# A change to a kernel

A Trainium2 kernel in raw Bass. Each change is traced through the code before it is run; then its result is given, and at the end why.

## The inputs

From the reference program:

~~~python
D_MODEL = 1024
BATCH = 1
SEQ = 128
DEPTH = 2
DEC_BATCH = 1
DEC_SEQ = 512
PAST_LEN = 128
GRID_W = 64
HEAD_DIM = 64
N_HEADS = D_MODEL // HEAD_DIM
H_RET = N_HEADS // 2
H_NA = N_HEADS - H_RET
RET_DK = HEAD_DIM
RET_DV = HEAD_DIM
RET_CHUNK = 128
WIN_R = 8
WIN_C = 16
NA_QB = 16
NA_KBW = NA_QB + WIN_C
NA_NCB = GRID_W // NA_QB
MLA_HEADS = N_HEADS
MLA_Q_LORA = 384
MLA_KV_LORA = 256
MLA_NOPE = 64
MLA_ROPE = 32
MLA_V = 64
MLA_SCALE = (MLA_NOPE + MLA_ROPE) ** -0.5
ROPE_BASE = 10000.0
D_FF = 4 * D_MODEL
Q_BLOCK = 128
N_A_LAYERS = (DEPTH + 1) // 2
N_C_LAYERS = DEPTH // 2
EPS = 1e-6
NEG_INF = -1e30
AC_IN = 2 * H_RET * RET_DK + 2 * H_RET * RET_DV + 3 * H_NA * HEAD_DIM
AC_OUT = H_RET * RET_DV + H_NA * HEAD_DIM
C_IN = MLA_Q_LORA + MLA_KV_LORA + MLA_ROPE
kernel_name = 'hybrid_retention_na_mla_flow_step'
~~~

The reference program's inputs, by name, type and shape:

~~~text
x_prompt: float32 [1, 128, 1024]
x_sample: float32 [1, 512, 1024]
state_ret_fwd: float32 [1, 1, 8, 64, 64]
state_ret_bwd: float32 [1, 1, 8, 64, 64]
cache_na_k: float32 [1, 1, 8, 128, 64]
cache_na_v: float32 [1, 1, 8, 128, 64]
cache_mla_ckv: float32 [1, 1, 128, 256]
cache_mla_kpe: float32 [1, 1, 128, 32]
c: float32 [1, 1024]
c_ctx: float32 [1024]
w_ada: float32 [2, 1024, 6144]
b_ada: float32 [2, 6144]
norm_gains: float32 [2, 4, 1024]
w_mlp_in: float32 [2, 1024, 4096]
w_mlp_out: float32 [2, 4096, 1024]
w_in_ac: float32 [1, 1024, 3584]
w_out_ac: float32 [1, 1024, 1024]
ret_decay_fwd: float32 [1, 8]
ret_decay_bwd: float32 [1, 8]
na_rpb: float32 [1, 8, 15, 31]
w_in_c: float32 [1, 1024, 672]
mla_q_norm: float32 [1, 384]
mla_kv_norm: float32 [1, 256]
w_uq: float32 [1, 384, 1536]
w_uk: float32 [1, 256, 1024]
w_uv: float32 [1, 256, 1024]
w_out_c: float32 [1, 1024, 1024]
~~~

## The kernel

This version passes the check below. Parts that the changes do not touch are left out, as marked.

~~~python
from contextlib import ExitStack
import concourse.bass as bass
from concourse import mybir
F32 = mybir.dt.float32
F32R = mybir.dt.float32r
ALU = mybir.AluOpType
ACT = mybir.ActivationFunctionType
AX = mybir.AxisListType
P = 128
D = 1024
KD = D // P
TL, TC = 512, 128
T = TL + TC
NP = 128
HALF = T // 2
ROWS, GRID_W = 8, 64
BLK = P // ROWS
NB = TL // P
HD = 64
NH = 8
NH_MLA = 16
KW = 32
NKEY = KW * ROWS
RPB_R, RPB_C = 15, 31
KQ, KKV = 3, 2
ROPE = 32
# ... lines 27 to 30 left out
MLA_SCALE = 96 ** -0.5
LN2 = 0.6931471805599453
LOWEST = -3.0e38
STAGE = 4
PIECE = 1024
# ... lines 36 to 38 left out
NORMS = (("in0", 0), ("y0a", KD), ("in0m", KD), ("y0m", KD), ("in1", KD), ("cq", KQ), ("ckv", KKV),
         ("y1a", KD), ("in1m", KD), ("y1m", KD))
STAGES = (("ac", 20, "units", "a"), ("rv", 4, "values", ""), ("nv", 4, "values", ""), ("out0", 8, "sweeps", "a"),
          ("up00", 8, "half0", "a"), ("down00", 8, "half0", "a"), ("up00b", 8, "half1", "a"),
# ... lines 43 to 49 stand in the diff
          ("down11", 8, "units", "d"), ("up12", 8, "units", "a"), ("down12", 8, "units", "d"),
          ("up13", 8, "units", "a"), ("down13", 8, "sweeps", "d"))
TILES = {name: n for name, n, _, _ in STAGES}
KIND = {name: kind for name, _, kind, _ in STAGES}
KEEP = {"out0": 8, "down03": 8, "in_c": 5, "out1": 8, "down13": 5}
SECOND = {"out0": (2, 3, 4, 5, 6, 7, 0, 1), "down03": (2, 3, 4, 5, 6, 7, 0, 1), "in_c": (3, 4, 5, 1, 0, 2),
          "out1": (2, 3, 4, 5, 6, 7, 0, 1), "down13": (3, 4, 5, 6, 7, 2, 1, 0)}
# ... lines 57 to 62 stand in the diff
        out[row[0]] = at
        at += row[1]
    out["end"] = at
# ... lines 66 to 104 left out
def split_plan():
    slots, before, after = [], [], []
    free, last = {}, -1
    for name, k in PIECES:
        for j in range(k):
            n = PIECE_AT[name] + j
            wide = name in WIDE and (j >= 2 or name not in ENTRY)
# ... lines 112 to 143 left out
PIECE_AT = first_of(PIECES)
UNIT_AT = first_of(UNITS)
# ... lines 146 to 149 left out
WIDE = ("out0", "up00", "down00", "down03", "in_c", "out1", "up10", "down10", "down13")
ENTRY = ("out0", "down03", "out1", "down13")
SLOT, BEFORE, SPLIT_AFTER = split_plan()
BY_HAND = tuple(range(PIECE_AT["out0"] + 2)) + (PIECE_AT["out1"], PIECE_AT["out1"] + 1) \
    + tuple(PIECE_AT["in_c"] + j for j in range(3, 7))
EVAC = evacuations()
ADA = {}
MOD_NO = {"in0": 0, "in0m": 1, "in1": 2, "in1m": 3}
AFFINE_NO = {"in0": 0, "in0m": 1, "in1m": 2}
PAIRS = NH // 2
# ... lines 160 to 165 stand in the diff
ADA_START = 1
GRP = 512
SLAB_K = 4
# ... lines 169 to 171 left out
GROUPS = tuple((0, j) for j in range(4, 12)) + tuple((1, j) for j in range(12))
# ... lines 173 to 175 left out
V_BANKS = (4, 3, 5, 6, 7)
# ... lines 177 to 187 left out
    for at, (name, u) in enumerate(units):
# ... lines 189 to 198 left out
def build(nc, i, o):
    top = ExitStack()
    with top:
        def sem(name):
            return top.enter_context(nc.semaphore(name))
        def sb(name, shape, dt=F32, stack=top):
            return stack.enter_context(nc.sbuf_tensor(name, shape, dt))
        def lay(offset, *rows):
            with ExitStack() as s:
                if offset:
                    sb(f"pad{len(pads)}", [P, offset * 256], stack=s)
                    pads.append(offset)
                return [sb(name, shape, dt, s) for name, shape, dt in rows]
        pads = []
        ps = top.enter_context(nc.psum_tensor("ps", [P, 8, 512], F32))
# ... lines 214 to 219 left out
        def pair(g, rows=slice(0, P)):
            b = first_bank(g)
            return ps[rows, b:b + 2, 0:HALF]
        def single(g, rows=slice(0, P)):
# ... lines 224 to 226 left out
        def two(ap):
            return ap.rearrange("p (n c) -> p n c", n=2)
        xT = sb("xT", [P, KD, T])
        ident = sb("ident", [P, P])
# ... lines 231 to 243 left out
        nt = sb("nt", [P, 2, T])
        stage = sb("stage", [P, STAGE, PIECE])
# ... lines 246 to 265 left out
        bias, mask, pA, pTA, kpast, vpast, nvs, smA, gnr = lay(
# ... lines 267 to 270 left out
        [dpos] = lay(105, ("dpos", [P, 1024], F32))
        [dback] = lay(128, ("dback", [P, 1024], F32))
        [nkt] = lay(134, ("nkt", [P, NH, HD], F32))
        s32 = [sq[:, 0, 0:384], sq[:, 1, 0:384], nt[:, 0, 0:384], nt[:, 1, 0:384]]
        hM_hi, hM_lo, r32, s2, h2_hi, h2_lo, yT = lay(
            0, ("hM_hi", [P, KD, T], F32R), ("hM_lo", [P, KD, T], F32R), ("r32", [P, 2, T], F32), ("s2", [P, 2, T], F32),
            ("h2_hi", [P, CH, T], F32R), ("h2_lo", [P, CH, T], F32R), ("yT", [P, KD, T], F32))
        qm, km, vm, ck_hi, ck_lo = lay(
# ... lines 279 to 284 stand in the diff
        [tokc] = lay(126, ("tokc", [P, 288], F32))
        cq_hi, cq_lo = lay(88, ("cq_hi", [P, KQ, T], F32R), ("cq_lo", [P, KQ, T], F32R))
        wx_hi, wx_lo = lay(110, ("wx_hi", [P, EXTRA, PIECE], F32R), ("wx_lo", [P, EXTRA, PIECE], F32R))
        w3_hi, w3_lo = lay(8, ("w3_hi", [P, 2, PIECE], F32R), ("w3_lo", [P, 2, PIECE], F32R))
        wm_hi, wm_lo = lay(0, ("wm_hi", [P, 5, PIECE], F32R), ("wm_lo", [P, 5, PIECE], F32R))
        pT, qB = lay(112, ("pT", [P, P_RING, TL], F32), ("qB", [P, 2, 2, TL], F32))
        side = [SLOT[PIECE_AT["uv"] + e] for e in range(2)]
# ... lines 292 to 295 left out
        part_a = [nt[:, 1, 0:TL], rstd[:, 0:TL]]
# ... lines 297 to 301 left out
        const_in, rows_in, x_in = sem("const_in"), sem("rows_in"), sem("x_in")
# ... lines 303 to 306 left out
        w_in = [sem(f"w_in{n}") for n in range(STAGE)]
        ret_in, na_in, na_bias_in, mla_in = sem("ret_in"), sem("na_in"), sem("na_bias_in"), sem("mla_in")
# ... lines 309 to 311 left out
        w_hi_done, w_lo_done = sem("w_hi_done"), sem("w_lo_done")
        unit_done, act_evac, dve_evac = sem("unit_done"), sem("act_evac"), sem("dve_evac")
# ... lines 314 to 338 left out
        h2_hi_done, h2_lo_done = sem("h2_hi_done"), sem("h2_lo_done")
        cn_full, cn_hi, cn_lo = sem("cn_full"), sem("cn_hi"), sem("cn_lo")
# ... lines 341 to 347 stand in the diff
        m_s, m_e, m_pv, m_sum, m_out, sum_a, sum_b = [
            sem(n) for n in ("m_s", "m_e", "m_pv", "m_sum", "m_out", "sum_a", "sum_b")]
        y_t, y_out, gy_done, xN_first, xN_done = [sem(n) for n in ("y_t", "y_out", "gy_done", "xN_first", "xN_done")]
        class Chain:
            def __init__(self, engine, name):
                self.engine, self.sem, self.n, self.at = engine, sem(name), 0, 0
            def link(self, instruction):
                self.n += 1
                instruction.then_inc(self.sem, 1)
                self.engine.wait_ge(self.sem, self.at + self.n)
        w_ac = i["w_in_ac"][0].rearrange("(k p) m -> p k m", p=P)
        mats = {
# ... lines 360 to 370 left out
        def piece_source(name, j):
# ... lines 372 to 375 left out
                c = RV_COL if name == "rv" else NV_COL
                return w_ac[:, 2 * j:2 * j + 2, c:c + 512]
# ... lines 378 to 385 stand in the diff
            if name.startswith("up"):
                layer, c = int(name[2]), int(name[3])
# ... lines 388 to 391 left out
            return mats[name][:, :, P * j:P * (j + 1)]
# ... lines 393 to 404 left out
                    if name == "in_c" and IN_C[piece_tile(name, n - PIECE_AT[name])] == 5:
# ... lines 406 to 408 left out
        def piece_done(n):
            name, j = piece_used(n)
            if name == "unit":
                return unit_done, j + 1
            return (vm_done, 6 * (j + 1)) if name == "uv" else (v_done, j + 1 + 4 * (name == "nv"))
# ... lines 414 to 418 left out
        def lo_place(n):
            s = SLOT[n]
# ... lines 421 to 431 stand in the diff
            nc.scalar.activation(hi_place(n)[:, 0:width], stage[:, n % STAGE, 0:width], ACT.Copy)\
                .then_inc(w_hi_done, 1)
        def dve_split(dve, n):
            if n >= PIECE_AT["end"]:
# ... lines 436 to 438 left out
            nc.vector.tensor_tensor(lo_place(n)[:, 0:width], stage[:, n % STAGE, 0:width],
                                    hi_place(n)[:, 0:width].bitcast(F32), ALU.subtract).then_inc(w_lo_done, 1)
        def split_after(g):
            return [n for n in range(PIECE_AT["end"]) if SPLIT_AFTER[n] == g and n not in BY_HAND]
        def slab_place(m):
# ... lines 444 to 449 stand in the diff
        def result_parts(k, s, y):
            first, w = 40 * s, 24 if s else 40
# ... lines 452 to 455 left out
        spare = stage[:, 2:4, :].rearrange("p n c -> p (n c)")
        gn_square = [spare[:, T * m:T * (m + 1)] for m in range(PAIRS - 1)] + [rstd[:]]
        def back_place(h):
            return two(dback[:]) if h >= 3 else sq[:, :, 0:512]
# ... lines 460 to 463 left out
        def _(sp):
            def load_piece(name, j):
                n = PIECE_AT[name] + j
                src = piece_source(name, j)
                if n >= STAGE:
# ... lines 469 to 474 stand in the diff
            def load_slab(m):
                layer, group = GROUPS[m // SLABS]
# ... lines 477 to 479 left out
                src = i["w_ada"][layer].rearrange("(k p) m -> p k m", p=P)
                sp.dma_start(slab_place(m), src[:, k:k + SLAB_K, GRP * group:GRP * (group + 1)])\
                    .then_inc(slab_in[m % 2], 16)
            def load_mlp(layer):
                ops, _ = ADA[layer]
                for name, _ in mlp_stages(layer):
                    for j in range(dict(PIECES)[name]):
                        load_piece(name, j)
                        n, count = ops.get((name, j), (0, 0)) if j < 8 else (0, 0)
                        for o in range(n, n + count):
                            if o % (2 * SLAB_K) == 0:
                                if o == OPS * (G_MLP0 if layer else G_AC):
                                    sp.wait_ge(unit_done, UNIT_AT[f"down{layer}0"] + 8)
                                load_slab(o // (2 * SLAB_K))
            def table_rows():
                rpb = i["na_rpb"][0]
                at = rpb[:, ROWS - 1:ROWS, 0:1]
                src = bass.AP(at.tensor, at.offset, [[RPB_R * RPB_C, NH], [-RPB_C, ROWS], [1, ROWS * RPB_C]])
                sp.dma_start(rpb_rows[:], src).then_inc(rpb_in, 16)
            sp.dma_start(ident[:], i["c_ident"]).then_inc(const_in, 16)
# ... lines 500 to 561 left out
            for j in range(STAGE):
                load_piece("in_c", j)
            for j in range(STAGE, dict(PIECES)["in_c"] - 1):
                load_piece("in_c", j)
            sp.wait_ge(unit_done, UNIT_AT["in_c"])
            sp.wait_ge(ada_acc, OPS * G_MLP0)
# ... lines 568 to 577 stand in the diff
            load_pieces("uv")
            load_pieces("out1")
            load_mlp(1)
            for a, b in ((0, 4), (4, 7), (7, 8)):
                sp.wait_ge(y_out, b)
                cols = slice(P * a, P * b)
# ... lines 584 to 588 left out
        def _(pe):
            mm = nc.tensor.matmul
            def free_pair(g):
# ... lines 592 to 594 left out
                if g >= back:
                    a, d = EVAC[g - back]
                    if a:
                        pe.wait_ge(act_evac, a)
                    if d:
                        pe.wait_ge(dve_evac, d)
            def unit(name, u, k_tiles, m, x_hi, x_lo, ready=None, base=0, wide=None, beside=None, part=None):
                wide = wide or m
                g, n, (_, only) = UNIT_AT[name] + u, PIECE_AT[name] + unit_piece(name, u), unit_tile(name, u)
                halves = (0, 1) if only is None and part is None else (only if part is None else part,)
                pe.wait_ge(w_lo_done, n + 1)
                free_pair(g)
                hi, lo = [w[:, 0:k_tiles * wide].rearrange("p (k m) -> p k m", k=k_tiles)[:, :, base:base + m]
                          for w in (hi_place(n), lo_place(n))]
                for j, k in enumerate(range(k_tiles)):
                    if beside and j in beside:
                        beside[j]()
                    if ready:
                        ready(k, j)
                    for s in halves:
                        out = ps[0:m, first_bank(g) + (s if only is None else 0), 0:HALF]
                        xh, xl = [(x[k] if isinstance(x, list) else x[:, k, :])[:, half(s)] for x in (x_hi, x_lo)]
                        mm(out, lo[:, k], xh, start=j == 0, stop=False)
                        mm(out, hi[:, k], xl, start=False, stop=False)
                        last = mm(out, hi[:, k], xh, start=False, stop=j == k_tiles - 1)
                if part != 0:
                    last.then_inc(unit_done, 1)
            def unit_pair(name, u, k_tiles, m, x_hi, x_lo, ready):
                n = [PIECE_AT[name] + unit_piece(name, u + e) for e in range(2)]
                pe.wait_ge(w_lo_done, max(n) + 1)
                for e in range(2):
                    free_pair(UNIT_AT[name] + u + e)
                for k in range(k_tiles):
                    ready(k, k)
                    for e in range(2):
# ... lines 630 to 637 left out
                        if k == k_tiles - 1:
                            last.then_inc(unit_done, 1)
            def units_beside(units, part, beside=None):
                pe.wait_ge(w_lo_done, units[-1] + 1)
# ... lines 642 to 644 left out
                for k, at_once in steps:
# ... lines 646 to 648 left out
                    for g in at_once:
# ... lines 650 to 654 left out
                        if part and k == KD - 1:
                            last.then_inc(unit_done, 1)
# ... lines 657 to 712 left out
            def spread_rows(s):
# ... lines 714 to 717 left out
                for b in range(NB):
                    to = out[:, 0:ROWS * (cols.stop - cols.start)].rearrange("p (c r) -> p r c", r=ROWS)[:, 2 * b:2 * b + 2, :]
# ... lines 720 to 778 left out
            def ret_scores(m, kt):
                if m or kt > 1:
                    pe.wait_ge(sd_done, NB * m + kt - 1)
                for e in range(2):
                    rows = slice(64 * e, 64 * e + 64)
# ... lines 784 to 786 left out
            def ret_context(m):
                if m:
                    pe.wait_ge(ret_out, m)
                for e in range(2):
                    rows = slice(64 * e, 64 * e + 64)
# ... lines 792 to 800 left out
            def ret_end(m):
                pe.wait_ge(qe_done, m + 1)
                pe.wait_ge(state_done, 1)
                for s in range(2):
                    for e in range(2):
                        rows = slice(64 * e, 64 * e + 64)
# ... lines 807 to 855 left out
            def na_scores(t):
# ... lines 857 to 859 left out
                for e in range(2):
                    rows, out = slice(64 * e, 64 * e + 64), ps[:, 2 * (t % 2) + e, :]
# ... lines 862 to 866 left out
                if b < NB:
                    for e in range(2):
                        rows, out = slice(64 * e, 64 * e + 64), ps[:, 2 * (t % 2) + e, :]
# ... lines 870 to 932 left out
            def project_out(layer):
                name = f"out{layer}"
                def ready(k, j):
# ... lines 936 to 942 left out
            def mlp(layer):
                y_name, x_name = f"y{layer}a", f"in{layer}m"
                base = 40 * layer
                for name, c in mlp_stages(layer):
                    s = unit_tile(name, 0)[1] if c == 0 else None
                    for u in range(16 if c == NCH - 1 and name[0] == "d" else 8):
# ... lines 949 to 952 left out
                        else:
                            def ready(k, j):
                                pe.wait_ge(h2_lo_done, base + k + 1)
# ... lines 956 to 974 left out
            def past_keys():
                pe.wait_ge(mla_in, 16 * 3)
                for k in range(KKV):
                    nc.tensor.transpose(ps[:, 6, P * k:P * (k + 1)], pastc[:, P * k:P * (k + 1)], ident[:])
                nc.tensor.transpose(ps[0:ROPE, 7, 0:P], pastc[:, 256:288], ident[:]).then_inc(pc_t, 1)
# ... lines 980 to 989 left out
            for u in (0, 1, 2, 3, 4, 5, 8, 9, 10, 11):
                j, s = unit_tile("in_c", u)
                if u == 8:
                    past_keys()
                    unit_pair("in_c", 6, KD, P, hM_hi, hM_lo, h_ready("in1", 1))
# ... lines 995 to 1013 stand in the diff
                free_pair(g)
                for k in range(KKV):
                    c = 512 * k + P * (m % 4)
                    wh, wl = [w[:, c:c + P] for w in (hi_place(n), lo_place(n))]
                    for s in range(2):
# ... lines 1019 to 1022 left out
                        last = mm(out, wh, xh, start=False, stop=k == KKV - 1)
                last.then_inc(unit_done, 1)
            pe.wait_ge(tok_out, 1)
# ... lines 1026 to 1034 left out
            def rough_scores(p, e, b):
# ... lines 1036 to 1041 left out
                mm(ps[:, 1, 0:NP], q, k_hi[e][:, TL:T], start=True, stop=True).then_inc(a_s, 1)
            for j in range(12):
                s, b = j // 6, j % 6
                n = PIECE_AT["uv"] + s
                pe.wait_ge(w_lo_done, n + 1)
                if j == 2:
                    pe.wait_ge(act_evac, EVAC[UNIT_AT["uk"] + 7][0])
# ... lines 1049 to 1121 left out
            def values(p, ki):
# ... lines 1123 to 1185 left out
        def _(act):
            chain = Chain(act, "act_chain")
            f = nc.scalar.activation
            def square(name, s, k, src):
# ... lines 1190 to 1194 left out
                dst = sq[:, k % 2, half(s)] if k else rstd[:, half(s)]
# ... lines 1196 to 1242 left out
            def split(name, u):
                for n in split_after(UNIT_AT[name] + u):
                    act_split(act, n)
            act.wait_ge(rows_out, 1)
            f(cexp[:], vecT[:, ROW_C:ROW_C + 16], ACT.Exp, scale=-1.0).then_inc(c_exp, 1)
            def token_squares(b):
                dst = (sq, nt)[b % 2][:].rearrange("p n t -> p (n t)")[:, 0:D]
# ... lines 1250 to 1276 left out
            for j in range(20):
# ... lines 1278 to 1280 left out
                dst, scale = ((oT, 1.0), (kT, HD ** -0.5), (gate, 1.0), (oT[:, 4:KD], HD ** -0.5), (kn, 1.0))[j // 4]
# ... lines 1282 to 1425 left out
            def project_out(layer):
                name, y_name, x_name = f"out{layer}", f"y{layer}a", f"in{layer}m"
                for u in range(16):
# ... lines 1429 to 1432 left out
                    act.wait_ge(unit_done, g + 1)
                    square(y_name, s, u % 8, single(g))
                    f(yT[:, j, half(s)], single(g), ACT.Copy).then_inc(act_evac, 1)
# ... lines 1436 to 1444 left out
            def mlp(layer):
                y_name, x_name, v = f"y{layer}a", f"in{layer}m", 40 * layer
                for name, c in mlp_stages(layer):
                    early = c == 0 and unit_tile(name, 0)[1] == 0
                    for u in range(16 if c == NCH - 1 and name[0] == "d" else 8):
# ... lines 1450 to 1466 left out
                        elif c == 0:
                            g, (j, s) = UNIT_AT[name] + u, unit_tile(name, u)
                            act.wait_ge(unit_done, g + 1)
                            f(yT[:, j, half(s)], single(g), ACT.Copy).then_inc(act_evac, 1)
# ... lines 1471 to 1482 left out
            def past_copies():
# ... lines 1484 to 1486 left out
                act.wait_ge(km_zero, 3)
                f(kmas[64:96, TL:TL + NP], ps[0:ROPE, 7, 0:P], ACT.Copy).then_inc(pc_out, 1)
            def latents(u):
                g, (j, s) = UNIT_AT["in_c"] + u, unit_tile("in_c", u)
                j = IN_C[j]
                m = 64 if j == 5 else P
                act.wait_ge(unit_done, g + 1)
                f(cT[0:m, j, half(s)], single(g, slice(0, m)), ACT.Copy).then_inc(act_evac, 1)
                if j < KQ:
                    act.wait_ge(act_evac, EVAC[g][0])
                    square("cq", s, (u - 3) % 3, cT[:, j, half(s)])
                elif u >= 9 and j != 5:
                    act.wait_ge(act_evac, EVAC[g][0])
                    square("ckv", 1, u - 9, cT[:, j, half(1)])
            def query_high(s):
                for k in range(KQ):
                    act.wait_ge(cn_full, KQ * s + k + 1)
                    f(cq_hi[:, k, half(s)], nt[:, k % 2, half(s)], ACT.Copy).then_inc(cn_hi, 1)
# ... lines 1505 to 1529 left out
            split("in_c", 8)
            query_high(0)
            square_root("cq", 1, KQ * P)
            latents(9)
            for k in range(KKV):
                square("ckv", 0, k, cT[:, KQ + k, half(0)])
            split("in_c", 9)
            query_high(1)
            latents(10)
            split("in_c", 10)
            latents(11)
            split("in_c", 11)
            square_root("ckv", 0, KKV * P)
# ... lines 1543 to 1566 stand in the diff
                split("uk", m)
                act.wait_ge(unit_done, g + 1)
                for s in range(2):
                    src = ps[64 * s:64 * s + 64, first_bank(g):first_bank(g) + 2, 0:384]
                    last = f(km[0:64, 2 * m + s, :].rearrange("p (n c) -> p n c", n=2), src, ACT.Copy)
                last.then_inc(act_evac, 1)
            def rounded_sides(e):
                act.wait_ge(vm_done, 6 * (e + 1))
                plain, turned = km[64:96, 0, TL:T], km[64:96, 0, 0:TL]
                f(k_hi[e][64:96, 0:TL], turned, ACT.Copy)
                f(k_hi[e][64:96, TL:T], plain, ACT.Copy, scale=0.0)
                f(k_hi[e][96:P, 0:TL], turned, ACT.Copy, scale=0.0)
                f(k_hi[e][96:P, TL:T], plain, ACT.Copy)
            def rounded_head(p, e):
# ... lines 1581 to 1584 left out
                f(q_hi[e], qm[:, h, 0:TL], ACT.Copy).then_inc(hh_done, 1)
            def plain_query(p, e):
# ... lines 1587 to 1589 left out
                f(qB[64:96, p % 2, e, :], qm[96:P, h, 0:TL], ACT.Copy).then_inc(qb_pe, 1)
            def context_row(g):
                act.wait_ge(c_t, g + 1)
                f(qm[96:97, 4 * g:4 * g + 4, TL:T], ps[96:97, 4 + g % 3, :].rearrange("p (h c) -> p h c", h=4), ACT.Copy)                    .then_inc(c_row, 1)
# ... lines 1594 to 1614 left out
            def pair_high(p):
                act.wait_ge(m_out, p + 3)
                f(o_hi[p], qm[:, 2 * p, :], ACT.Copy).then_inc(o_hi_done, 1)
            act.wait_ge(kmas_done, NH_MLA)
            rounded_sides(0)
            rounded_head(0, 0)
            f(ident_r, ident[:], ACT.Copy).then_inc(pe_rows, 1)
# ... lines 1622 to 1637 left out
            for p in range(MLA_PAIRS):
                for i in range(10):
# ... lines 1640 to 1648 left out
                    if p == MLA_PAIRS - 1 and i == 3:
                        act.wait_ge(r_t, NH_MLA)
# ... lines 1651 to 1656 left out
            for k in range(KD):
                act.wait_ge(y_t, k + 1)
                src = ps[:, 2 * (k % 2):2 * (k % 2) + 2, :].rearrange("p n c -> p (n c)")[:, 0:T]
                f(ytok[:, :, P * k:P * (k + 1)], src.rearrange("p (b f) -> p b f", b=5), ACT.Copy).then_inc(y_out, 1)
        @block.vector
        def _(dve):
            chain = Chain(dve, "dve_chain")
            link = chain.link
# ... lines 1665 to 1778 left out
            def turned_out(j):
                b, g = j // 2, j % 2
                dve.wait_ge(x_t, j + 1)
                src, tiles = ps[:, 4 + (j if j < 8 else j + 2) % 4, :], slice(4 * g, 4 * g + 4)
                if b < NB:
                    dst = xT[:, tiles, 0:TL].rearrange("p k (c r) -> p k r c", r=ROWS)[:, :, 2 * b:2 * b + 2, :]
# ... lines 1785 to 1835 left out
            def decay_end():
# ... lines 1837 to 1847 left out
                for e in range(2):
                    rows = slice(64 * e, 64 * e + 64)
# ... lines 1850 to 1876 left out
            def centred(dst, src, mean):
                src, dst = [x.rearrange("p (h d) -> p h d", d=HD) for x in (src, dst)]
# ... lines 1879 to 1914 left out
            for b in range(5):
                src = ps[:, V_BANKS[b], :]
# ... lines 1917 to 1956 left out
            def na_rowmin(t, e):
# ... lines 1958 to 1962 left out
                add = bm[:, n % 2, e, :] if b < NB else bm[:, 0, 0, NKEY:NKEY + NP]
# ... lines 1964 to 2002 left out
            def split(name, u):
                for n in split_after(UNIT_AT[name] + u):
                    dve_split(dve, n)
# ... lines 2006 to 2022 left out
            def project_out(layer):
                name = f"out{layer}"
                y, x = (f"y{layer}a", layer, G1, 2 * layer), f"in{layer}m"
                for u in range(16):
                    if u == 8:
                        dve.wait_ge(act_evac, EVAC[UNIT_AT[name] + 7][0])
# ... lines 2029 to 2031 left out
            def mlp(layer):
# ... lines 2033 to 2035 left out
                for name, c in mlp_stages(layer):
                    early = c == 0 and unit_tile(name, 0)[1] == 0
                    for u in range(16 if c == NCH - 1 and name[0] == "d" else 8):
                        if early and name[0] == "u" and u == 0:
                            dve.wait_ge(act_evac, EVAC[UNIT_AT[f"out{layer}"] + 15][0])
# ... lines 2041 to 2054 left out
                        if name[0] == "d" and c:
                            dve.wait_ge(unit_done, g + 1)
# ... lines 2057 to 2060 left out
                            tt(y_, y_, p_, ALU.add).then_inc(dve_evac, 1)
# ... lines 2062 to 2071 left out
                        if name[0] == "u":
                            if s != 0:
                                dve.wait_ge(act_evac, EVAC[g][0])
# ... lines 2075 to 2082 left out
            def query_full(s, k):
# ... lines 2084 to 2086 left out
                ts(nt[:, k % 2, half(s)], nt[:, k % 2, half(s)], vecT[:, ROW_QN + k:ROW_QN + k + 1], None, ALU.mult)\
                    .then_inc(cn_full, 1)
            def query_low(s, k):
                dve.wait_ge(cn_hi, KQ * s + k + 1)
                tt(cq_lo[:, k, half(s)], nt[:, k % 2, half(s)], cq_hi[:, k, half(s)].bitcast(F32), ALU.subtract)\
                    .then_inc(cn_lo, 1)
                dve.wait_ge(cn_lo, KQ * s + k + 1)
            def add_square(name, s, k):
                dve.wait_ge(sq_done[s], NORM_AT[name] + k + 1)
                dve.wait_ge(added[s], ADD_AT[name] + k - 1)
                tt(rstd[:, half(s)], rstd[:, half(s)], sq[:, k % 2, half(s)], ALU.add).then_inc(added[s], 1)
# ... lines 2098 to 2131 left out
            def key_latents(k):
                for s in range(2):
                    dve.wait_ge(rstd_done[s], NORM_NO["ckv"] + 1)
                dve.wait_ge(cn_lo, 2 * KQ)
                dve.wait_ge(pc_out, 1)
                for s in range(2):
                    last = tt(nt[:, k, half(s)], cT[:, KQ + k, half(s)], spread("ckv", s), ALU.mult)
                link(last)
                gain = vecT[:, ROW_KVN + k:ROW_KVN + k + 1]
                ts(ckn[:, k, 0:TL], nt[:, k, 0:TL], gain, None, ALU.mult)
# ... lines 2142 to 2163 stand in the diff
                dve.wait_ge(c_s, g + 1)
                if g == 0:
                    dve.wait_ge(vm_done, 6)
# ... lines 2167 to 2169 left out
            def latent_peak(p, j):
                dve.wait_ge(a_s, 8 * p + j + 1)
                if p >= 2 and j == 0:
                    dve.wait_ge(r_t, 2 * (p - 1))
                src = ps[:, 0:2, :].rearrange("p n c -> p (n c)")[:, 0:T]
                nc.vector.tensor_reduce(peak[p % 2][:, 96 + j:97 + j], src, AX.X, ALU.max, negate=True).then_inc(a_max, 1)
# ... lines 2176 to 2182 stand in the diff
                    context_peaks(j - 7)
                if j >= 8:
                    latent_peak(0, j - 8)
            def late_sums(p, e):
# ... lines 2187 to 2190 left out
                tt(part_b[e], pT[:, n % P_RING, :], pT[:, (n + 2) % P_RING, :], ALU.add).then_inc(sum_b, 1)
                dve.wait_ge(sum_a, 4 * p + 2 + e + 1)
                dve.wait_ge(sum_b, 4 * p + 2 * e + 1)
                tt(part_b[e], part_b[e], part_a[e], ALU.add).then_inc(sum_b, 1)
# ... lines 2195 to 2204 left out
            def pair_scaled(p):
                tt(qm[:, 2 * p, 0:TL], ps[:, 4 + (p + 1) % 2, :], inv, ALU.mult).then_inc(m_out, 1)
# ... lines 2207 to 2248 left out
        def _(pool):
# ... lines 2250 to 2257 left out
            def add_square(name, s, k):
# ... lines 2259 to 2263 left out
                sub(rstd[:, half(s)], rstd[:, half(s)], sq[:, k % 2, half(s)], ALU.add).then_inc(added[s], 1)
            def decay_product(h):
                pool.wait_ge(d_exp, h + 1)
                sub(two(dmat[:, h % 4, :]), two(dmat[:, h % 4, :]), back_place(h), ALU.mult).then_inc(d_prod, 1)
                pool.wait_ge(d_prod, h - 2)
                diagonal = two(dmat[:, h % 4, :])[:, :, 384:512]
                sub(diagonal, diagonal, ident[:, None, :].to_broadcast([P, 2, P]), ALU.add).then_inc(d_used, 1)
# ... lines 2271 to 2276 left out
            nc.gpsimd.memset(bm[:, :, :, NKEY:NKEY + NP], 0.0).then_inc(bias_zero, 1)
# ... lines 2278 to 2287 left out
            for n in range(3 * PAIRS):
# ... lines 2289 to 2291 left out
                for e in range(2):
                    u = (16, 8, 0)[i3]
                    sub(bm[:, n % 2, e, 0:NKEY].rearrange("p (c r) -> p c r", r=ROWS),
                        bias_window(2 * m + e, u),
                        mask[:, (0, 1, 3)[i3], :].rearrange("p (c r) -> p c r", r=ROWS), ALU.add).then_inc(bm_done, 1)
# ... lines 2297 to 2301 left out
            def sweeps(y_name, x_name):
# ... lines 2303 to 2309 left out
            sweeps("y0a", "in0m")
            second_half("in0m")
            sweeps("y0m", "in1")
            pool.wait_ge(ada_acc, OPS * G_MLP0)
            pool.wait_ge(ada_red, G_MLP0 // 2)
            pool.wait_ge(unit_done, UNIT_AT["in_c"])
# ... lines 2316 to 2324 stand in the diff
                sub(ck_lo[:, k, :], ckn[:, k, :], ck_hi[:, k, :].bitcast(F32), ALU.subtract).then_inc(cn_lo, 1)
            pool.wait_ge(cn_lo, 2 * KQ + KKV)
# ... lines 2327 to 2333 stand in the diff
                h = 2 * p + e
                if p >= 2:
                    pool.wait_ge(m_s, CTX + 10 * (p - 2) + e + 1)
                nc.gpsimd.tensor_copy(qB[0:64, p % 2, e, :], qm[0:64, h, 0:TL]).then_inc(qb_nope, 1)
            def early_sums(p, e, which):
                n = CTX + 10 * p + e
                pool.wait_ge(m_e, n + 3 + 2 * which)
                if which == 0:
                    if p:
                        pool.wait_ge(sum_b, 4 * (p - 1) + 2 * e + 2)
                    sub(part_a[e], pT[:, n % P_RING, :], pT[:, (n + 2) % P_RING, :], ALU.add).then_inc(sum_a, 1)
                else:
                    pool.wait_ge(sum_a, 4 * p + e + 1)
                    sub(part_a[e], part_a[e], pT[:, (n + 4) % P_RING, :], ALU.add).then_inc(sum_a, 1)
            def pair_low(p):
                pool.wait_ge(o_hi_done, KD + p + 1)
                sub(o_lo[p], qm[:, 2 * p, :], o_hi[p].bitcast(F32), ALU.subtract).then_inc(o_lo_done, 1)
            pool.wait_ge(kmas_done, NH_MLA)
# ... lines 2352 to 2377 left out
def shape_constants():
# ... lines 2379 to 2404 left out
    rope = np.concatenate([cos, sin, cos * MLA_SCALE, sin * MLA_SCALE]).astype(np.float32)
# ... lines 2406 to 2428 left out
~~~

## The check

Each version is built for the chip and then run in the instruction-level simulator with its race detector on. The run must end, and the outputs must be finite and agree with the reference within bounds. A version can fail by a data race, a semaphore race, a deadlock, NaN or inf, wrong values, a read of memory that it has not written, or a refusal by the build. The simulator fills memory that was never written with NaN and refuses most reads of bytes that still belong to an earlier tile. The race detector takes semaphore waits and drains, with what follows from them, as order. Queue order serves between TensorE's matmuls and transposes, except in the row-tile case below; on another engine it does not order a compute instruction's write after an earlier compute instruction's read, whatever the distance. It also counts as data races, when nothing orders them, two engines on one PSUM bank and 32-partition quadrant, reads included; two matmuls from different row tiles of one tiling mode into one bank and quadrant; and two Pool instructions in which different Q7 cores both read or both write the same 16 partitions, the cores being counted from each operand's start partition. A wait on an engine's compute instruction covers its earlier compute instructions. Most reads of SBUF or PSUM bytes last written under another tensor's name are refused, padding included.

## Change 1, to the kernel above

~~~diff
--- before.py
+++ after.py
@@ -43,7 +43,7 @@
           ("down00b", 8, "half1", "a"), ("up01", 8, "units", "a"),
           ("down01", 8, "units", "d"), ("up02", 8, "units", "a"), ("down02", 8, "units", "d"),
           ("up03", 8, "units", "a"), ("down03", 8, "sweeps", "d"),
-          ("in_c", 6, "sweeps", "a"), ("uq", 8, "heads", "ad"), ("uk", 2, "keys", "a"), ("uv", 2, "values", ""),
+          ("in_c", 6, "sweeps", "a"), ("uq", 6, "heads", "a"), ("uk", 2, "keys", "a"), ("uv", 2, "values", ""),
           ("out1", 8, "sweeps", "a"),
           ("up10", 8, "half0", "a"), ("down10", 8, "half0", "a"), ("up10b", 8, "half1", "a"),
           ("down10b", 8, "half1", "a"), ("up11", 8, "units", "a"),
@@ -57,6 +57,7 @@
 PIECES = tuple((name, 2 * n - KEEP[name] if kind == "sweeps" else n) for name, n, kind, _ in STAGES)
 UNITS = tuple((name, {"units": n, "half0": n, "half1": n, "sweeps": 2 * n, "heads": 2 * n, "keys": 4 * n, "values": 0}[kind], who)
               for name, n, kind, who in STAGES)
+UQ_UNITS = tuple((kind, n) for n in range(4) for kind in "np") + tuple(("n", n) for n in range(4, 8))
 def first_of(table):
     out, at = {}, 0
     for row in table:
@@ -160,6 +161,7 @@
 N_NA = PAIRS * (NB + 1)
 MLA_PAIRS = NH_MLA // 2
 KEY_ORDER = (4, 0, 1, 2, 3)
+SWAP = [c ^ 1 for c in range(ROPE)]
 NKB = len(KEY_ORDER)
 CTX = 4
 P_RING = 8
@@ -279,6 +281,9 @@
             0, ("qm", [P, NH_MLA, T], F32), ("km", [P, NH_MLA, T + NP], F32), ("vm", [P, 6, D], F32),
             ("ck_hi", [P, KKV, T + NP], F32R), ("ck_lo", [P, KKV, T + NP], F32R))
         rope, ckn = lay(68, ("rope", [P, T], F32), ("ckn", [P, KKV, T + NP], F32))
+        ropeq, rt_b = lay(77, ("ropeq", [P, 2, T], F32), ("rt_b", [P, 2, T], F32))
+        [kpart] = lay(55, ("kpart", [P, 2, T], F32))
+        [qplain] = lay(103, ("qplain", [P, 2, T], F32))
         [kmas] = lay(134, ("kmas", [P, T + NP], F32))
         [cT] = lay(40, ("cT", [P, 6, T], F32))
         pastc, rt = lay(60, ("pastc", [P, 288], F32), ("rt", [P, 2, T], F32))
@@ -341,7 +346,7 @@
         pc_t, pc_out, tok_t, tok_out, kmas_done, km_rope, qrope_done, vm_done, vm_out, km_zero = [
             sem(n) for n in ("pc_t", "pc_out", "tok_t", "tok_out", "kmas_done", "km_rope", "qrope_done", "vm_done",
                              "vm_out", "km_zero")]
-        q_plain = sem("q_plain")
+        q_turned = sem("q_turned")
         c_s, c_max, c_t, c_row = [sem(n) for n in ("c_s", "c_max", "c_t", "c_row")]
         a_s, a_max, r_t, r_copy, pe_rows, hh_done, qb_nope, qb_pe = [
             sem(n) for n in ("a_s", "a_max", "r_t", "r_copy", "pe_rows", "hh_done", "qb_nope", "qb_pe")]
@@ -378,8 +383,6 @@
             if name == "in_c":
                 j = IN_C[piece_tile(name, j)]
                 return mats[name][:, :, P * j:min(P * (j + 1), 704)]
-            if name == "uq":
-                return mats[name][:, :, 2 * P * j:2 * P * (j + 1)]
             if name in ("uk", "uv"):
                 return mats[name][:, :, 512 * j:512 * (j + 1)]
             j = piece_tile(name, j)
@@ -421,11 +424,14 @@
             if s >= AHEAD:
                 return w3_lo[:, s - AHEAD, :]
             return w_lo[:, s, :] if s < 2 else wx_lo[:, s - 2, :] if s < 5 else wm_lo[:, s - 5, :]
+        def loads_until(n):
+            uq = range(PIECE_AT["uq"], PIECE_AT["uk"])
+            return sum(2 * KQ if m in uq else 1 for m in range(n % STAGE, n + 1, STAGE))
         def act_split(act, n):
             if n >= PIECE_AT["end"]:
                 return
             width = piece_width(n)
-            act.wait_ge(w_in[n % STAGE], 16 * (n // STAGE + 1))
+            act.wait_ge(w_in[n % STAGE], 16 * loads_until(n))
             if BEFORE[n] is not None:
                 used, count = piece_done(BEFORE[n])
                 act.wait_ge(used, count)
@@ -444,6 +450,8 @@
             return (slab_ac if m < SLABS * G_AC else slab_mlp)[:, m % 2]
         def acc_place(n):
             return (acc_ac if n < G_AC else acc_mlp)[:, n % ACC]
+        def turned_place(g):
+            return (rt, rt_b)[g % 2]
         o_tiles = [o8[:, k] for k in range(KD)]
         o_hi = [x[:, 0:T] for x in o_tiles]
         o_lo = [x[:, T:2 * T] for x in o_tiles]
@@ -469,6 +477,24 @@
                     sp.wait_ge(w_lo_done, n - STAGE + 1)
                 dst = stage[:, n % STAGE, 0:piece_width(n)].rearrange("p (k m) -> p k m", k=src.shape[1])
                 sp.dma_start(dst, src).then_inc(w_in[n % STAGE], 16)
+            def load_queries(j):
+                n = PIECE_AT["uq"] + j
+                sp.wait_ge(w_lo_done, n - STAGE + 1)
+                heads = mats["uq"].rearrange("p k (h c) -> p k h c", c=P)
+                dst = stage[:, n % STAGE, 0:KQ * 2 * P].rearrange("p (k e m) -> p k e m", k=KQ, e=2)
+                for e in range(2):
+                    kind, at = UQ_UNITS[2 * j + e]
+                    for k in range(KQ):
+                        src = heads[:, k, 2 * at:2 * at + 2, 0:64] if kind == "n" else heads[:, k, 4 * at:4 * at + 4, 64:96]
+                        to = dst[:, k, e, :].rearrange("p (h c) -> p h c", c=64 if kind == "n" else ROPE)
+                        load = sp.dma_start(to, src)
+                        load.then_inc(w_in[n % STAGE], 16)
+            def turned_query(g):
+                sp.wait_ge(q_turned, g + 1)
+                for a in range(4):
+                    rows = slice(ROPE * a, ROPE * (a + 1))
+                    sp.dma_start(qm[64:96, 4 * g + a, :], turned_place(g)[rows, 0, :]).then_inc(qrope_done, 16)
+                    sp.dma_start(qm[96:P, 4 * g + a, :], qplain[rows, g % 2, :]).then_inc(qrope_done, 16)
             def load_pieces(name):
                 for j in range(dict(PIECES)[name]):
                     load_piece(name, j)
@@ -568,10 +594,21 @@
             sp.wait_ge(ada_red, G_MLP0 // 2)
             sp.dma_start(pastc[:, 0:256], i["cache_mla_ckv"][0, 0]).then_inc(mla_in, 16)
             sp.dma_start(pastc[:, 256:288], i["cache_mla_kpe"][0, 0]).then_inc(mla_in, 16)
-            sp.dma_start(rope[:, 0:TL], i["c_rope"]).then_inc(mla_in, 16)
+            sp.dma_start(rope[0:64, 0:TL], i["c_rope"][0:64]).then_inc(mla_in, 16)
             load_piece("in_c", dict(PIECES)["in_c"] - 1)
-            load_pieces("uq")
+            for j in range(4):
+                load_queries(j)
+            for s in range(2):
+                for a in range(4):
+                    sp.dma_start(ropeq[ROPE * a:ROPE * (a + 1), s, 0:TL], i["c_rope"][ROPE * s:ROPE * (s + 1)])\
+                        .then_inc(const_in, 16)
+            for j in range(4, 6):
+                load_queries(j)
+            turned_query(0)
+            turned_query(1)
             load_pieces("uk")
+            turned_query(2)
+            turned_query(3)
             sp.wait_ge(tok_out, 1)
             sp.dma_start(o["new_mla_ckv"][0, 0], tokc[:, 0:256]).then_inc(stored, 16)
             sp.dma_start(o["new_mla_kpe"][0, 0], tokc[:, 256:288]).then_inc(stored, 16)
@@ -995,19 +1032,21 @@
                     query_sums()
                 unit("in_c", u, KD, 64 if IN_C[j] == 5 else P, hM_hi, hM_lo,
                      ready=h_ready("in1", s) if u == 0 else None, beside=beside.get(u))
-            for h in range(NH_MLA):
-                ready = (lambda k, j: pe.wait_ge(cn_lo, KQ + k + 1)) if h == 0 else None
-                unit("uq", h, KQ, P, cq_hi, cq_lo, ready=ready, base=P * (h % 2), wide=2 * P)
-                if h == 1:
+            for u in range(len(UQ_UNITS)):
+                ready = (lambda k, j: pe.wait_ge(cn_lo, KQ + k + 1)) if u == 0 else None
+                unit("uq", u, KQ, P, cq_hi, cq_lo, ready=ready, base=P * (u % 2), wide=2 * P)
+                if u == 1:
                     spread_root("ckv", 0)
                     spread_root("ckv", 1)
-                if h == 10:
-                    pe.wait_ge(cn_lo, 2 * KQ + KKV)
-                    for k in range(KKV):
-                        nc.tensor.transpose(ps[:, 6, P * k:P * (k + 1)], ckn[:, k, TL + NP:T + NP], ident[:])
-                    nc.tensor.transpose(ps[:, 7, 0:ROPE], cT[0:ROPE, 5, TL:T], ident[0:ROPE, 0:ROPE])\
-                        .then_inc(tok_t, 1)
+            def tokens_turned():
+                pe.wait_ge(cn_full, 2 * KQ + KKV)
+                for k in range(KKV):
+                    nc.tensor.transpose(ps[:, 6, P * k:P * (k + 1)], ckn[:, k, TL + NP:T + NP], ident[:])
+                nc.tensor.transpose(ps[:, 7, 0:ROPE], cT[0:ROPE, 5, TL:T], ident[0:ROPE, 0:ROPE])\
+                    .then_inc(tok_t, 1)
+            tokens_turned()
             g0, n0 = UNIT_AT["uk"], PIECE_AT["uk"]
+            pe.wait_ge(cn_lo, 2 * KQ + KKV)
             for m in range(8):
                 g, n = g0 + m, n0 + m // 4
                 pe.wait_ge(w_lo_done, n + 1)
@@ -1543,24 +1582,30 @@
             square_root("ckv", 1, KKV * P)
             act.wait_ge(act_evac, EVAC[UNIT_AT["in_c"] + 11][0])
             f(kmas[64:96, TL + NP:T + NP], cT[0:ROPE, 5, TL:T], ACT.Copy).then_inc(km_rope, 1)
-            for h in range(NH_MLA):
-                g = UNIT_AT["uq"] + h
-                split("uq", h)
+            for u, (kind, n) in enumerate(UQ_UNITS):
+                g = UNIT_AT["uq"] + u
+                split("uq", u)
                 act.wait_ge(unit_done, g + 1)
-                if h == 0:
+                if u == 0:
                     act.wait_ge(cn_lo, 2 * KQ)
-                f(two(qm[96:P, h, :]), pair(g, slice(64, 96)), ACT.Copy, scale=MLA_SCALE).then_inc(q_plain, 1)
-                f(two(qm[0:64, h, :]), pair(g, slice(0, 64)), ACT.Copy, scale=MLA_SCALE).then_inc(act_evac, 1)
-                if h in (3, 5):
-                    k = h // 2 - 1
+                if kind == "p":
+                    if n >= 2:
+                        act.wait_ge(qrope_done, 128 * (n - 1))
+                    last = f(two(qplain[:, n % 2, :]), pair(g), ACT.Copy, scale=MLA_SCALE)
+                else:
+                    for e in range(2):
+                        last = f(two(qm[0:64, 2 * n + e, :]), pair(g, slice(64 * e, 64 * e + 64)), ACT.Copy,
+                                 scale=MLA_SCALE)
+                last.then_inc(act_evac, 1)
+                if u in (4, 6):
+                    k = u // 2 - 2
                     act.wait_ge(pc_out, 1)
                     act.wait_ge(cn_full, 2 * KQ + k + 1)
                     f(ck_hi[:, k, :], ckn[:, k, :], ACT.Copy).then_inc(cn_hi, 1)
-                if h == 11:
-                    act.wait_ge(tok_t, 1)
-                    f(tokc[:, 0:256], ps[:, 6, 0:256], ACT.Copy)
-                    f(tokc[:, 256:288], ps[:, 7, 0:ROPE], ACT.Copy).then_inc(tok_out, 1)
-            act.wait_ge(qrope_done, NH_MLA)
+            act.wait_ge(tok_t, 1)
+            f(tokc[:, 0:256], ps[:, 6, 0:256], ACT.Copy)
+            f(tokc[:, 256:288], ps[:, 7, 0:ROPE], ACT.Copy).then_inc(tok_out, 1)
+            act.wait_ge(qrope_done, 32 * NH_MLA)
             act.wait_ge(km_rope, 2)
             for m in range(8):
                 g = UNIT_AT["uk"] + m
@@ -2142,22 +2187,30 @@
                 ts(ckn[:, k, TL + NP:T + NP], nt[:, k, TL:T], gain, None, ALU.mult).then_inc(cn_full, 1)
             def key_positions():
                 dve.wait_ge(act_evac, EVAC[UNIT_AT["in_c"] + 11][0])
-                tt(rt[0:ROPE, 0, 0:TL], cT[0:ROPE, 5, 0:TL], rope[0:ROPE, 0:TL], ALU.mult)
-                link(tt(rt[0:ROPE, 1, 0:TL], cT[ROPE:64, 5, 0:TL], rope[ROPE:64, 0:TL], ALU.mult))
-                tt(kmas[64:96, 0:TL], rt[0:ROPE, 0, 0:TL], rt[0:ROPE, 1, 0:TL], ALU.add).then_inc(km_rope, 1)
-            for h in range(NH_MLA):
-                g = UNIT_AT["uq"] + h
-                if h in (2, 4):
-                    key_latents(h // 2 - 1)
-                if h == 7:
+                tt(kpart[0:ROPE, 0, 0:TL], cT[0:ROPE, 5, 0:TL], rope[0:ROPE, 0:TL], ALU.mult)
+                link(tt(kpart[0:ROPE, 1, 0:TL], cT[ROPE:64, 5, 0:TL], rope[ROPE:64, 0:TL], ALU.mult))
+                tt(kmas[64:96, 0:TL], kpart[0:ROPE, 0, 0:TL], kpart[0:ROPE, 1, 0:TL], ALU.add).then_inc(km_rope, 1)
+            def turned_queries(n, g):
+                if n == 0:
+                    dve.wait_ge(const_in, 16 * 9)
+                    dve.wait_ge(km_zero, 3)
+                if n >= 2:
+                    dve.wait_ge(qrope_done, 128 * (n - 1))
+                dve.wait_ge(act_evac, EVAC[g][0])
+                to, plain = turned_place(n), qplain[:, n % 2, :]
+                link(nc.vector.stream_shuffle(to[:, 1, :], plain, SWAP))
+                link(tt(to[:, 1, :], to[:, 1, :], ropeq[:, 1, :], ALU.mult))
+                link(tt(to[:, 0, :], plain, ropeq[:, 0, :], ALU.mult))
+                tt(to[:, 0, :], to[:, 0, :], to[:, 1, :], ALU.add).then_inc(q_turned, 1)
+            for u, (kind, n) in enumerate(UQ_UNITS):
+                g = UNIT_AT["uq"] + u
+                if u in (2, 4):
+                    key_latents(u // 2 - 1)
+                if u == 8:
                     key_positions()
-                split("uq", h)
-                dve.wait_ge(q_plain, h + 1)
-                if h >= 2:
-                    dve.wait_ge(qrope_done, h - 1)
-                tt(two(rt[64:P, h % 2, :]), pair(g, slice(64, P)), two(rope[64:P, :]), ALU.mult).then_inc(dve_evac, 1)
-                dve.wait_ge(dve_evac, EVAC[g][1])
-                tt(qm[64:96, h, :], rt[64:96, h % 2, :], rt[96:P, h % 2, :], ALU.add).then_inc(qrope_done, 1)
+                split("uq", u)
+                if kind == "p":
+                    turned_queries(n, g)
             dve_split(dve, PIECE_AT["uv"])
             dve_split(dve, PIECE_AT["uv"] + 1)
             def context_peaks(g):
@@ -2176,7 +2229,8 @@
             for j in range(12):
                 dve.wait_ge(vm_done, j + 1)
                 if j == 0:
-                    dve.wait_ge(unit_done, UNIT_AT["uq"] + NH_MLA)
+                    dve.wait_ge(unit_done, UNIT_AT["uk"])
+                    dve.wait_ge(qrope_done, 32 * NH_MLA)
                 nc.vector.tensor_copy(vm[:, j % 6, 512 * (j // 6):512 * (j // 6 + 1)], ps[:, 4 + (j + 2) % 4, :])\
                     .then_inc(vm_out, 1)
                 if j >= 7 and j < 11:
@@ -2316,9 +2370,9 @@
             pool.wait_ge(added[1], ADD_AT["in1"])
             nc.gpsimd.memset(kmas[96:97, :], 1.0).then_inc(km_zero, 1)
             pool.wait_ge(km_zero, 1)
-            nc.gpsimd.memset(rope[64:96, TL:T], MLA_SCALE).then_inc(km_zero, 1)
+            nc.gpsimd.memset(ropeq[:, 0, TL:T], 1.0).then_inc(km_zero, 1)
             pool.wait_ge(km_zero, 2)
-            nc.gpsimd.memset(rope[96:P, TL:T], 0.0).then_inc(km_zero, 1)
+            nc.gpsimd.memset(ropeq[:, 1, TL:T], 0.0).then_inc(km_zero, 1)
             pool.wait_ge(km_zero, 3)
             for k in range(KKV):
                 pool.wait_ge(cn_hi, 2 * KQ + k + 1)
@@ -2327,7 +2381,7 @@
             pool.wait_ge(km_rope, 2)
             pool.wait_ge(pc_out, 1)
             pool.wait_ge(tok_out, 1)
-            pool.wait_ge(qrope_done, NH_MLA)
+            pool.wait_ge(qrope_done, 32 * NH_MLA)
             for h in range(NH_MLA):
                 nc.gpsimd.tensor_copy(km[64:97, h, :], kmas[64:97, :]).then_inc(kmas_done, 1)
             def plain_query(p, e):
~~~

### Trace

1. Hunks in order.
- STAGES: `uq` becomes 6 pieces, evacuated by "a" only; `UQ_UNITS` and `SWAP` are new.
- Layout: `ropeq`, `rt_b`, `kpart`, `qplain` are new overlays; semaphore `q_plain` becomes `q_turned`.
- `piece_source` loses its `uq` branch; `loads_until` changes the `w_in` wait; `turned_place` is added.
- SP: `load_queries` (6 DMAs per piece), `turned_query` (8 DMAs on `qrope_done`), and 8 `ropeq` loads on `const_in`.
- PE: 12 `uq` units; the token transposes into banks 6 and 7 move after them.
- ACT: evacuates into `qm` or `qplain`; the token copies move after the loop.
- DVE: `stream_shuffle` and products into `rt`/`rt_b`; `key_positions` uses `kpart`; the `vm` waits change.
- Pool: memsets `ropeq`; `qrope_done` waits become 512.

2. Unit counts. `UQ_UNITS` is n0 p0 n1 p1 n2 p2 n3 p3 n4 n5 n6 n7, twelve entries. The "heads" entry gives 2*6 = 12 units and 6 pieces of two. "n" units cover heads 2n and 2n+1 for n = 0..7, sixteen heads; "p" units cover 4n..4n+3 for n = 0..3, also sixteen. The counts agree.

3. Does the piece in `stage` match what `unit` reads? `load_queries` uses "(k e m)" with e=2, m=128, so column k*256 + e*128 + m. `unit` takes `wide=2 * P`, `base=P * (u % 2)`, the same columns. 768 columns fit in 1024. The body of `piece_width` is left out; the old piece was 3*256 = 768 as well.

4. `w_in`. Six DMAs add 96 on one slot. `loads_until(n)` counts 6 for every `uq` piece on that slot and 1 for others, so the wait is the full sum. The next load into the slot waits `w_lo_done, n - STAGE + 1`, which follows the split that met the wait. No other piece's increment can stand in for a missing one.

5. Space and overlays, in KiB from the overlay base. `cT` 40–55, `kpart` 55–60, `pastc` 60–61.125, `rt` to 66.125, `rope` 68–70.5, `ckn` to 76.5, `ropeq` 77–82, `rt_b` 82–87, `cq` 88–103, `qplain` 103–108, `wx` from 110. These are disjoint. `km` is 40–88 and `vm` 88–112. `km` writes on ACT follow `qrope_done` 512 and `km_rope` 2, so the reads of `rt`, `rt_b`, `ropeq` and `kpart` are over. `vm` covers `qplain`, and its first copy now waits `qrope_done, 32 * NH_MLA` = 512. That closes the reuse after the phase.

6. First writes before reads. `ropeq[:, s, 0:TL]` comes from 8 DMAs, `ropeq[:, :, TL:T]` from two memsets. DVE waits `const_in, 16 * 9` and `km_zero, 3`. One `const_in` increment (`ident`) is printed plus the 8; other users are left out, but if 9 is the total the wait is complete. `qplain` is written in full by ACT and read after `act_evac, EVAC[g][0]`.

7. Arithmetic. `qplain` carries MLA_SCALE and `ropeq` holds plain cos and sin, so the sum equals the old `rope[64:P]` product if the old turned columns are a c^1 permutation with the sign in sin. The constants' lines are left out, so that is not decided here. Columns TL:T use 1 and 0, giving the plain query as before. `qm[96:P]` gets scaled plain values, as the old copy did.

8. Is there a cycle? ACT p2 (u=5) waits `qrope_done` 128. SP reaches `turned_query(0)` after `load_queries(4)` and `(5)`, which need the splits of uq0 and uq1, needed by PE before u=4 in any case. `turned_query(1)` needs q_turned 2, from u=3. The `uk` loads come after it and need uq2 and uq3 split. ACT at u=4 waits `cn_full` from DVE u=2, which lies behind `turned_queries(0)` only. ACT p3 needs 256, both groups issued before `uk`. No cycle shows; SPLIT_AFTER's values are left out.

9. Moved token transposes. PE waits `cn_full, 2 * KQ + KKV`, after both `key_latents`, so `ckn` is written. These also follow `rstd_done`, so a `spread_root` result was consumed. ACT waits `tok_t` after its loop and PE waits `tok_out` after `uk`. `pe.wait_ge(cn_lo, 2 * KQ + KKV)` still precedes `uk`, which reads `ck_lo`. Nothing is lost by the move.

10. DVE chain. Shuffle, product and product are each linked. For n=2 the rewrite of `rt[:, 1, :]` follows a `qrope_done` wait whose first increments follow `q_turned` 1, and the alternation with `rt_b` covers n=1. `key_positions` writes `kpart`, not `rt`, so it does not collide with a pending DMA source.

11. `qrope_done`: can the intermediate waits be met by the wrong DMAs? The lines are `act.wait_ge(qrope_done, 128 * (n - 1))` and the same on DVE for n >= 2. `turned_query(g)` issues 8 DMAs of 16, 128 per group, all on one semaphore.
- Group 0: SP waits `q_turned` 1, issues 8 DMAs reading `rt[:, 0]` and `qplain[:, 0]`.
- Group 1: SP waits only `q_turned` 2. DVE's n=1 pass has no `qrope_done` wait, since that stands under `if n >= 2`; ACT's p1 has none either. So 8 more DMAs can be issued while group 0 is in flight.
- Sixteen DMAs can now supply 256 towards ACT's wait for 128 at u=5 (n=2). For example, group 0 with 112 and group 1 with 16 meets it.

12. Does anything order group 0's completion before group 1's increments? SP has no wait on `qrope_done`, and the stage loads between them wait only `w_lo_done`. The Trainium skill's DMA page says completion is not FIFO per issuing engine, and that two DMAs in flight sharing a semaphore can meet a wait before the earlier has landed. So `qrope_done >= 128` does not prove that group 0 is done. After it, ACT p2 overwrites `qplain[:, 0]` and DVE n=2 overwrites `rt`, while a group 0 DMA may still read them.

13. The last trip: p3 waits 256, while group 2's DMAs may be in flight after q_turned 3. Group 2 sits behind the `uk` loads, but none of those wait for group 1 either. The same mixing is possible. The final waits for 512 take the whole total and are sound.

14. Weighing. The counts, overlays and waits at the phase ends hold. The first fault met is ACT's or DVE's wait for 128 on `qrope_done`, which increments of either group can meet; the overwrites of `qplain` and `rt` are its data side. The detector should name the wait itself, so a semaphore race is forecast ahead of a data race. Remaining doubt lies in how the detector orders DMAs of one queue and in the unprinted constants.

Verdict before the run: it fails with a semaphore race (chance of passing: 17 in 100).

### Result

The version failed with a semaphore race.

~~~text
SemaphoreRace: Activation (I-13805) waits for semaphore $225 qrope_done >= 128, which can be met by SP (I-483) (incremented it to 16), SP (I-484) (incremented it to 32), SP (I-485) (incremented it to 48), SP (I-486) (incremented it to 64), SP (I-487) (incremented it to 80), SP (I-488) (incremented it to 96), SP (I-489) (incremented it to 112), SP (I-490) (incremented it to 128) and also by SP (I-484) (incremented it to 32), SP (I-485) (incremented it to 48), SP (I-486) (incremented it to 64), SP (I-487) (incremented it to 80), SP (I-488) (incremented it to 96), SP (I-489) (incremented it to 112), SP (I-490) (incremented it to 128), SP (I-492) (incremented it to 144): on hardware the wait may pass after either.
~~~

## Trying a fix

Steps 11 and 12 found this fault: Activation's wait for qrope_done >= 128 can count group 1's SP (I-492), which raises the count to 144, in place of group 0's SP (I-483). Making SP wait for 128 * g before group g orders later increments after all those counted, for DVE's waits and for step 13's 256 as well.

~~~diff
--- before.py
+++ after.py
@@ -492,4 +492,6 @@
             def turned_query(g):
                 sp.wait_ge(q_turned, g + 1)
+                if g:
+                    sp.wait_ge(qrope_done, 128 * g)
                 for a in range(4):
                     rows = slice(ROPE * a, ROPE * (a + 1))
~~~

Group g's eight DMAs now start only after all 128 * g earlier increments, so neither 128 nor 256 can be met by a later group, and the final 512 stays the total. SP waits only for DMAs it has already issued, so no cycle is added and no semaphore or space is needed. The remaining risk is a hidden second fault: the left-out rope constants and their sign, other const_in users, or an overlay. Chance of passing: 77 in 100.

The patched version passed the check.

The run confirms that the added wait in `turned_query` removes the race and brings no deadlock; the patched version was not run on a chip. The patch cures the fault. It gives up the overlap between groups. The wait for 384 before group 3 is not needed: `q_turned` 4 already follows DVE's wait for 256, and the final waits take all 512. No other printed place needs mending.

## Why change 1 failed

The rule is the one for a wait for at least a count: an increment that it did not count and that can stand in for a counted one is safe only if ordered after the wait or after the counted increments. `sp.wait_ge(q_turned, g + 1)` gave neither between groups 0 and 1.

In the first kernel `qrope_done` was raised by 1 by DVE alone, in order.

A chip could be harmed (not run). The Trainium skill's DMA page says completion is not FIFO per issuing engine and reports stale data on trn2 when in-flight DMAs share a semaphore. Here `qplain` or `rt` could be overwritten while a DMA still reads it.

The trace in hindsight. The forecast was right; steps 11 and 12 decided it. Two slips. Step 12 speaks of stage loads between group 0 and group 1, but none stand there: `turned_query(1)` follows `turned_query(0)` directly and `load_pieces("uk")` comes after both; the conclusion is unchanged. Step 8 says that DVE's u=2 work lies behind `turned_queries(0)` only; in the code `split("uq", 0)`, `split("uq", 1)` and the waits inside `key_latents` come first too.

Step 14's data side was not reported by the run. Steps 6, 7 and 8 left open the `const_in` total, the sign in the sine rows and the `SPLIT_AFTER` values. The patched version keeps `const_in, 16 * 9`, `SWAP` and the load order, and its pass settles the first two in the simulator and shows no deadlock there.

To carry over. When a count once raised in order by one compute engine is turned into DMA completions, check each wait for a partial total: if a later group can be issued before that wait has passed and before the groups that it counts have landed, the total does not say which group is done. Either order the later group after that wait, or make the issuing engine wait for the earlier groups before it issues the next, or give each group its own buffer and wait for the whole, or do not share the semaphore.
